# A change to a kernel

A Trainium2 kernel in Tile for eight cores. Each change is traced through the code before it is run; then its result is given, and at the end why.

## The inputs

From the reference program:

~~~python
D_MODEL = 1024
BATCH = 1
SEQ = 2048
DEPTH = 1
D_MIX = D_MODEL
D_LRU = D_MIX // 2
LRU_HEADS = 8
LRU_HEAD_DIM = D_LRU // LRU_HEADS
CONV_WIDTH = 4
LRU_C = 8.0
D_GLA = D_MIX - D_LRU
GLA_HEADS = 4
GLA_DV = D_GLA // GLA_HEADS
GLA_DK = GLA_DV // 2
GLA_GATE_RANK = 16
GLA_GATE_NORM = 16.0
GLA_CHUNK = 64
N_GROUPS = 4
EXPERTS_PER_GROUP = 8
N_EXPERTS = N_GROUPS * EXPERTS_PER_GROUP
TOP_K = 2
D_EXPERT = D_MODEL // 2
MOE_BLOCK = 256
D_IN_PROJ = 2 * D_LRU + 2 * GLA_HEADS * GLA_DK + 2 * D_GLA + GLA_GATE_RANK
EPS = 1e-6
kernel_name = "hybrid_rglru_gla_hmoe_adaln"
_drawn_inputs = setup_float32
def setup_float32(seed: int = 0) -> dict:
    key = jax.random.key(0)
    ks = jax.random.split(key, 32)
    f32 = jnp.float32
    L = DEPTH
    qk = GLA_HEADS * GLA_DK
    def nrm(k, shape, scale):
        return jax.random.normal(k, shape, f32) * scale
    a_c = jax.random.uniform(ks[14], (L, D_LRU), f32, 0.9, 0.999)
    a_base = a_c ** (1.0 / LRU_C)
    lru_lambda = jnp.log(a_base) - jnp.log1p(-a_base)
    return {
        "x": nrm(ks[0], (BATCH, SEQ, D_MODEL), 1.0),
        "c": nrm(ks[1], (BATCH, D_MODEL), 1.0),
        "w_ada": nrm(ks[2], (L, D_MODEL, 6 * D_MODEL), D_MODEL ** -0.5),
        "b_ada": nrm(ks[3], (L, 6 * D_MODEL), 0.02),
        "g_mix": 1.0 + nrm(ks[4], (L, D_MODEL), 0.1),
        "g_ffn": 1.0 + nrm(ks[5], (L, D_MODEL), 0.1),
        "g_final": 1.0 + nrm(ks[6], (D_MODEL,), 0.1),
        "w_in": nrm(ks[7], (L, D_MODEL, D_IN_PROJ), D_MODEL ** -0.5),
        "conv_w": nrm(ks[8], (L, CONV_WIDTH, D_LRU), CONV_WIDTH ** -0.5),
        "conv_b": nrm(ks[9], (L, D_LRU), 0.02),
        "lru_wr": nrm(ks[10], (L, LRU_HEADS, LRU_HEAD_DIM, LRU_HEAD_DIM), LRU_HEAD_DIM ** -0.5),
        "lru_br": nrm(ks[11], (L, D_LRU), 0.02),
        "lru_wi": nrm(ks[12], (L, LRU_HEADS, LRU_HEAD_DIM, LRU_HEAD_DIM), LRU_HEAD_DIM ** -0.5),
        "lru_bi": nrm(ks[13], (L, D_LRU), 0.02),
        "lru_lambda": lru_lambda,
        "gla_wa2": nrm(ks[15], (L, GLA_GATE_RANK, qk), GLA_GATE_RANK ** -0.5),
        "gla_ba": nrm(ks[16], (L, qk), 0.02),
        "gla_gnorm": 1.0 + nrm(ks[17], (L, GLA_DV), 0.1),
        "w_out": nrm(ks[18], (L, D_MIX, D_MODEL), D_MIX ** -0.5),
        "w_coarse": nrm(ks[19], (L, D_MODEL, N_GROUPS), D_MODEL ** -0.5),
        "b_coarse": nrm(ks[20], (L, N_GROUPS), 0.01),
        "w_fine": nrm(ks[21], (L, D_MODEL, N_EXPERTS), D_MODEL ** -0.5),
        "b_fine": nrm(ks[22], (L, N_EXPERTS), 0.01),
        "w_gate": nrm(ks[23], (L, N_EXPERTS, D_MODEL, D_EXPERT), D_MODEL ** -0.5),
        "w_up": nrm(ks[24], (L, N_EXPERTS, D_MODEL, D_EXPERT), D_MODEL ** -0.5),
        "w_down": nrm(ks[25], (L, N_EXPERTS, D_EXPERT, D_MODEL), D_EXPERT ** -0.5),
    }
def setup_float32(seed=0):
    import zlib
    import numpy as np
    out = dict(_drawn_inputs(seed))
    spreads = {}
    factors = {'lru_br': 7.129, 'lru_bi': 4.157, 'gla_ba': 7.774, 'b_coarse': 24.418, 'b_fine': 18.445}
    for name, (base, spread) in spreads.items():
        noise = np.random.default_rng([zlib.crc32(name.encode()), seed]).standard_normal(out[name].shape)
        drawn = base * np.exp(spread * noise) if base else spread * noise
        out[name] = __import__('jax').numpy.asarray(drawn.astype(out[name].dtype))
    for name, factor in factors.items():
        out[name] = (out[name] * factor).astype(out[name].dtype)
    return out
def setup_inputs():
    return {k: jnp.asarray(v).astype(jnp.bfloat16) for k, v in setup_float32(0).items()}
~~~

## The kernel

This version passes the check below. Parts that the changes do not touch are left out, as marked.

~~~python
import numpy as np
import ml_dtypes
from concourse import mybir
import concourse.bass as bass
import concourse.tile as tile
from concourse.replica_groups import get_cc_xor_peer_info
F32 = mybir.dt.float32
BF = mybir.dt.bfloat16
U32 = mybir.dt.uint32
I32 = mybir.dt.int32
ALL = ("core_a", "core_b", "hbm")
G = [list(range(8))]
OP = mybir.AluOpType
ACT = mybir.ActivationFunctionType
AX = mybir.AxisListType
# ... lines 16 to 22 left out
def kernel(tc, ins, outs):
    nc = tc.nc
    V, A, T, GP, SP = nc.vector, nc.scalar, nc.tensor, nc.gpsimd, nc.sync
    out = outs[0]
    ins = {k: v[(slice(None),) * len(v.shape)] for k, v in ins.items()}
    x = ins["x"][0]
    w_in = ins["w_in"][0].rearrange("(k p) f -> p k f", p=128)
    pid = nc.partition_id()
    table = np.zeros((8, 16), np.float32)
    for r in range(8):
# ... lines 33 to 39 stand in the diff
    cst = np.concatenate([np.eye(128, dtype=np.float32), tri - np.eye(128, dtype=np.float32), tri * blk], 1)
    cst_d = nc.inline_tensor(cst.astype(ml_dtypes.bfloat16))
    seg = np.ones((1, 256), np.float32)
    seg[0, ::64] = 0.0
    from contextlib import ExitStack
    with ExitStack() as es:
        P = es.enter_context(tc.sbuf_pool(name="P", bufs=1))
        D = es.enter_context(tc.tile_pool(name="D", bufs=1, space=bass.MemoryType.DRAM))
# ... lines 48 to 73 left out
        tab = P.tile([128, 16], F32, name="tab")
# ... lines 75 to 84 left out
        SP.dma_start(out=ccol[:], in_=ins["c"].flatten().rearrange("(p o) -> p o", o=1))
        A.dma_start(out=cb[:], in_=cst_d[:, :])
        SP.dma_start(out=wada[:, 0:2048], in_=ins["w_ada"][0, :, 0:2048])
        SP.dma_start(out=xt[:, 0], in_=x[bass.ds(pid * 256, 128), :])
        A.dma_start(out=xh[:], in_=x[bass.ds(((pid + 7) % 8) * 256 + 252, 4), :])
        SP.dma_start(out=xt[:, 1], in_=x[bass.ds(pid * 256 + 128, 128), :])
        for n, k in names[:8]:
            GP.dma_start(out=vrow[off[n]:off[n] + k, :], in_=ins[n].flatten().rearrange("(a p) -> a p", p=128))
        A.dma_start(out=tab[:], in_=table_d[bass.ds(pid, 1), :].broadcast_to([128, 16]))
        SP.dma_start(out=win[:, :, 2560:2576], in_=w_in[:, :, 2560:2576])
        SP.dma_start(out=wa2[:], in_=ins["gla_wa2"][0])
        SP.dma_start(out=win[:, :, 0:256], in_=w_in[:, :, 0:256])
        for n, k in names[8:]:
            GP.dma_start(out=vrow[off[n]:off[n] + k, :], in_=ins[n].flatten().rearrange("(a p) -> a p", p=128))
        ones = P.tile([128, 128], BF, name="ones")
        V.memset(ones[:], 1.0)
# ... lines 101 to 106 left out
        iota = P.tile([128, 256], BF, name="iota")
        iotap = P.tile([128, 1], F32, name="iotap")
        pmk = P.tile([1, 4], F32, name="pmk")
        GP.iota(iota[:], pattern=[[1, 256]], base=0, channel_multiplier=0, allow_small_or_imprecise_dtypes=True)
        GP.iota(iotap[:], pattern=[[0, 1]], base=0, channel_multiplier=1, allow_small_or_imprecise_dtypes=True)
# ... lines 112 to 120 left out
        wg_all = ins["w_gate"][0].rearrange("e (k p) f -> p e k f", p=128)
        wu_all = ins["w_up"][0].rearrange("e (k p) f -> p e k f", p=128)
        wd_all = ins["w_down"][0].rearrange("e (k p) f -> p e k f", p=128)
# ... lines 124 to 127 left out
        def after(later, earlier, why):
            tc.add_manual_dep(later.ins, earlier.ins.name, mybir.DependencyInfo(mybir.DependencyClass.Sync, mybir.DependencyReason.DATA), reason=why)
            return later
        sp_last = []
        def spd(dep=None, **kw):
            d_ = SP.dma_start(**kw)
            if sp_last:
                tc.add_manual_dep(d_.ins, sp_last[-1].ins.name, mybir.DependencyInfo(mybir.DependencyClass.NoSync, mybir.DependencyReason.DATA), reason="order")
            if dep is not None:
                after(d_, dep, "pace")
            sp_last.append(d_)
# ... lines 139 to 147 left out
        def warm(pt, n, prev):
            for _ in range(n):
                m_ = T.matmul(pt[:, 0:256], lhsT=ident, rhs=iota[:], start=True, stop=True)
                prev = nosync(m_, prev) if prev is not None else m_
            return prev
        def col(n, i=0, k=1):
            return vec[:, off[n] + i:off[n] + i + k]
        with ExitStack() as ep:
# ... lines 156 to 217 left out
            warm(ps.tile([128, 256], F32, name="pwarm", tag="pm"), 9, pxl)
# ... lines 219 to 228 left out
            for k in range(8):
                src = pxs[k // 2][:, k % 2]
# ... lines 231 to 248 left out
            for a_, b_ in [(256, 512), (1280, 1536), (1536, 2048)]:
                spd(dep=mk1 if first else None, out=win[:, :, a_:b_], in_=w_in[:, :, a_:b_])
                first = False
                if a_ == 256:
                    for bd, nm in ((bdr, "lru_wr"), (bdi, "lru_wi")):
                        src = ins[nm][0].rearrange("(t h) i j -> h i t j", h=2)
# ... lines 255 to 274 left out
        with ExitStack() as ep:
# ... lines 276 to 297 left out
            def lx_gate(t):
                pr = ps.tile([128, 2, 256], F32, name="pr", tag="t")
# ... lines 300 to 318 left out
            for j in range(2):
                pg = ps.tile([128, 256], F32, name="pg", tag="t")
# ... lines 321 to 386 left out
            for a in range(2):
# ... lines 388 to 390 left out
                dst = kkm[:, a].rearrange("p (j q) (b c) -> p j (q b) c", q=2, c=64)[:, :, 0:4:3, :]
# ... lines 392 to 403 left out
            for n in range(4):
                a, hf = n // 2, (n % 2) * 64
# ... lines 406 to 409 left out
            for n in range(4):
                for j in range(2):
                    dst = st[:, n, j] if n < 3 else payo[:, j * 128:(j + 1) * 128]
                    if n == 0:
                        V.tensor_copy(dst, pkv[n % 2][:, (n // 2) * 2 + j])
                    else:
                        V.scalar_tensor_tensor(dst, st[:, n - 1, j], dn[:, j, n:n + 1], pkv[n % 2][:, (n // 2) * 2 + j], op0=OP.mult, op1=OP.add)
# ... lines 417 to 422 left out
            V.tensor_copy(pay[:, 134:138], hl[:, :, 255:256].squeeze(2))
# ... lines 424 to 436 left out
            for j in range(2):
                p = proj(1024 + j * 128, 128)
                for q in range(2):
                    h, qs = 2 * j + q, slice(q * 64, q * 64 + 64)
                    V.scalar_tensor_tensor(qd[qs, h], p[qs, 0:256], 0.125, eb[qs, j], op0=OP.mult, op1=OP.mult)
                    GP.tensor_tensor(qdd[qs, h].rearrange("p (n c) -> p n c", c=64), qd[qs, h].rearrange("p (n c) -> p n c", c=64),
                                     dd[qs, j, 0:4].unsqueeze(2).to_broadcast([64, 4, 64]), op=OP.mult)
# ... lines 444 to 451 left out
            def dv(i_):
                if dvl:
                    nosync(i_, dvl[-1])
                dvl.append(i_)
                return i_
            tpre = nosync(A.preload_act_table_set("exp_and_others"), gy_last)
            dv(mod_sum(16, 48, mall2))
# ... lines 459 to 461 left out
            def g_proj(h):
                gps[h] = proj(2048 + h * 128, 128)
                t_ = nosync(A.activation(gt_[:, h], gps[h][:, 0:256], ACT.Tanh, scale=0.5), tpre if h < 2 else wexp)
                if h < 2:
                    dv(g_gate(h))
                return t_
            g_proj(0)
            sh = [128, 6, 8]
            mk = tab[:, 0:8].unsqueeze(1).to_broadcast(sh)
            lm = M.tile(sh, F32, name="lm")
            cl = M.tile(sh, F32, name="cl")
            wts = M.tile(sh, F32, name="wts")
            dv(V.tensor_tensor(lm[:], payall[:, :, 128:134].rearrange("p r f -> p f r"), mk, op=OP.mult))
            dv(V.tensor_tensor_scan(cl[:].rearrange("p f r -> p (f r)"), sg6[:].rearrange("p f r -> p (f r)"), lm[:].rearrange("p f r -> p (f r)"), 0.0, op0=OP.mult, op1=OP.add))
            dv(V.tensor_tensor(cl[:], cl[:, :, 7:8].to_broadcast(sh), cl[:], op=OP.subtract))
            dv(V.scalar_tensor_tensor(mod[:, 32:40], mod[:, 32:40], 1.0, col("g_ffn", 0, 8), op0=OP.add, op1=OP.mult))
            dv(V.tensor_copy(mhl[:, 0], mod[:, 16:48]))
            dv(V.tensor_tensor(mhl[:, 1], mod[:, 16:48], mhl[:, 0], op=OP.subtract))
# ... lines 480 to 485 left out
            for a in range(2):
                psc = ps.tile([128, 4, 128], F32, name="psc", tag="t")
                for h in range(4):
                    sm_ = T.matmul(psc[:, h], lhsT=kd[:, h // 2, a * 128:(a + 1) * 128], rhs=qd[:, h, a * 128:(a + 1) * 128], start=True, stop=True)
                pscs.append(psc)
                sc_last = sm_
            def mask_sc(a):
                dv(V.tensor_tensor(scm[:, a], pscs[a][:], gmask.unsqueeze(1).to_broadcast([128, 4, 128]), op=OP.mult))
            dv(V.tensor_tensor(wts[:], wts[:], mk, op=OP.mult))
# ... lines 495 to 498 left out
            dv(V.tensor_scalar(sin[:, 0], payb[:, 0, 0:128], wts[:, 0, 0:1], None, op0=OP.mult))
            for r in range(1, 7):
                dst = sin[:, 0] if r < 6 else sinb[:, 0]
                dv(V.scalar_tensor_tensor(dst, payb[:, r, 0:128], wts[:, 0, r:r + 1], sin[:, 0], op0=OP.mult, op1=OP.add))
# ... lines 503 to 507 left out
            GP.tensor_tensor(pr7[:, 0:3], pr7[:, 0:3], pr7[:, 4:7], op=OP.add)
            GP.tensor_tensor(pr7[:, 0:2], pr7[:, 0:2], pr7[:, 2:4], op=OP.add)
            GP.tensor_tensor(sinb[:, 1], pr7[:, 0], pr7[:, 1], op=OP.add)
            dv(V.tensor_tensor(hp[:], wts[:, 2:6, :], payall[:, :, 134:138].rearrange("p r f -> p f r"), op=OP.mult))
            dv(V.tensor_reduce(hin[:], hp[:], axis=AX.X, op=OP.add))
            ewin.close()
            WT = es.enter_context(tc.sbuf_pool(name="WT", bufs=1, side="right", reuse_waits="tile"))
            def wtiles(pool, i):
                return tuple(pool.tile([128, 8, 512], BF, name=f"sw{m}{i}") for m in "gu") + (pool.tile([128, 4, 1024], BF, name=f"swd{i}"),)
            def load_w(dst, src, dep=None):
                d_ = spd(dep=dep, out=dst, in_=src)
                if len(wloads) > 2:
                    after(d_, wloads[-3], "window")
                wloads.append(d_)
            def load_h(dst, src, dep=None):
                n = dst.shape[1] // 2
                for q in range(2):
                    load_w(dst[:, q * n:q * n + n], src[:, q * n:q * n + n], dep)
            wloads = []
            def load_static(i, which, dep=None):
                for q in which:
                    dst, src = sww[i][q], (wg_all, wu_all, wd_all)[q]
                    load_h(dst[:], src[:, bass.ds(pid * 4 + i, 1)].squeeze(1), dep)
            sww = [wtiles(WT, 0), [WT.tile([128, 8, 512], BF, name=f"sw{m}1") for m in "gu"]]
            load_static(0, (0, 1, 2))
            load_static(1, (0,))
            wu1 = wu_all[:, bass.ds(pid * 4 + 1, 1)].squeeze(1)
            load_w(sww[1][1][:, 0:4], wu1[:, 0:4])
            load_w(sww[1][1][:, 4:6], wu1[:, 4:6])
            def mod_rows(i, dst, ps, mm0, c0):
                for hf in range(2):
                    p = ps.tile([128, 4, 128], F32, name="pbc", tag="t")
                    for j in range(4):
                        for q in range(2):
                            mm_ = T.matmul(p[:, j], lhsT=mhl[:, q, i * 8 + hf * 4 + j:i * 8 + hf * 4 + j + 1].to_broadcast([128, 128]), rhs=ident,
# ... lines 543 to 545 left out
                    c_ = A.copy(dst[:, hf * 512:(hf + 1) * 512], p[:].rearrange("p j c -> p (j c)"))
# ... lines 547 to 549 left out
            for i, dst in ((0, gt1bc),):
                mmr, wlast = mod_rows(i, dst, ps, mmr, wlast)
# ... lines 552 to 554 left out
            def out_head(h):
                j = h // 2
                dst = dsts[h]
                for a in range(2):
                    m_ = T.matmul(dst[:, a * 128:(a + 1) * 128], lhsT=vt[:, a, h * 128:(h + 1) * 128], rhs=scm[:, a, h], start=True, stop=False)
                    nosync(m_, mmr)
                    for n in (2 * a, 2 * a + 1):
                        if n > 0:
                            T.matmul(dst[:, n * 64:(n + 1) * 64], lhsT=Lb[:, j, n], rhs=qd[:, h, n * 64:(n + 1) * 64], start=False, stop=False)
                    last_mm[0] = T.matmul(dst[:, a * 128:(a + 1) * 128], lhsT=sinb[:, j], rhs=qdd[:, h, a * 128:(a + 1) * 128], start=False, stop=True)
                nosync(A.activation(osq[:, h], dst, ACT.Square), lnpre)
            def gate_head(h):
                dv(V.tensor_tensor(gs[:, h], gs[:, h], dsts[h], op=OP.mult))
            def lru_out(t):
                dv(V.tensor_tensor_scan(hl[:, t], aa[:, t], u[:, t], hin[:, t:t + 1], op0=OP.mult, op1=OP.add))
                gpm[0] = GP.tensor_tensor(mixin[:, t], hl[:, t], gy[:, t], op=OP.mult)
            def norm_head(h):
                pq = ps.tile([128, 256], F32, name="pq", tag="t")
                pm_ = T.matmul(pq[:], lhsT=ones[:], rhs=osq[:, h], start=True, stop=True)
# ... lines 574 to 576 left out
                dv(V.scalar_tensor_tensor(mixin[:, 4 + h], gs[:, h], gn2[:], ro[:, h], op0=OP.mult, op1=OP.mult))
# ... lines 578 to 582 left out
            warm(pwt, 13, mmr)
# ... lines 584 to 586 left out
            for h in (2, 3):
                dv(g_gate(h))
            for t, h in ((0, None), (1, 0), (2, 1), (3, 2)):
                lru_out(t)
                if h is not None:
# ... lines 592 to 596 left out
        PF = es.enter_context(tc.sbuf_pool(name="PF", bufs=1))
        rec3 = PF.tile([128, 8, 512], BF, name="rec3")
# ... lines 599 to 602 left out
        rall = PB.tile([128, 8, 8], F32, name="rall")
        sel = PF.tile([128, 2, 2, 128], BF, name="sel")
        fold = PF.tile([128, 128], F32, name="fold")
        nosync(GP.memset(sel[:], 0.0), gpm[0])
        for b in range(2):
            for hf in range(2):
                nosync(GP.tensor_copy(sel[:, b, hf, hf * 64:hf * 64 + 64], ident[:, b * 64:b * 64 + 64]), gpm[0])
# ... lines 610 to 629 stand in the diff
            ps = e2s.enter_context(tc.psum_pool(name="ps3", bufs=4, reuse_waits="tile"))
            pw_ = e2s.enter_context(tc.psum_pool(name="pw", bufs=1, reuse_waits="tile"))
            C = e2s.enter_context(tc.sbuf_pool(name="C", bufs=1, side="right"))
            x1 = C.tile([128, 2, 1024], F32, name="x1")
            h2f = C.tile([128, 2, 1024], F32, name="h2f")
            h2hi = C.tile([128, 2, 1024], BF, name="h2hi")
            h2lo = C.tile([128, 2, 1024], BF, name="h2lo")
# ... lines 637 to 641 left out
            pw = [[pw_.tile([128, 512], F32, name=f"pw{a}{hf}") for hf in range(2)] for a in (1, 0)][::-1]
            wm = [None]
            def wout(a, hf, k0, k1):
                for k in range(k0, k1):
                    wm[0] = T.matmul(pw[a][hf][:], lhsT=mixin[:, k, a * 128:(a + 1) * 128], rhs=w_out[:, k, hf * 512:(hf + 1) * 512], start=(k == 0), stop=(k == 7))
            def x1_mul(a, hf):
                sl = slice(hf * 512, (hf + 1) * 512)
                dv(V.tensor_tensor(x1[:, a, sl], pw[a][hf][:], gt1bc[:, sl], op=OP.mult))
            def x1_add(a, hf, E=V):
                sl = slice(hf * 512, (hf + 1) * 512)
                i_ = E.tensor_tensor(x1[:, a, sl], x1[:, a, sl], xt[:, a, sl], op=OP.add)
                if E is V:
                    dv(i_)
                q_ = A.activation(jk[:, sl], x1[:, a, sl], ACT.Square, scale=1.0 / 32, accum_out=ss2[:, a, hf:hf + 1])
                if hf == 1:
                    dv(V.tensor_scalar(rs2[:, a:a + 1], ss2[:, a, 0:1], EPS, None, op0=OP.add))
                return i_, q_
            def stat(a):
                A.activation(rs2[:, a:a + 1], ss2[:, a, 1:2], ACT.Ln, bias=rs2[:, a:a + 1])
                r_ = A.activation(rs2[:, a:a + 1], rs2[:, a:a + 1], ACT.Exp, scale=-0.5)
                rs_last.append(r_)
            rs_last = []
            def norm2(a, hf):
                sl = slice(hf * 512, (hf + 1) * 512)
                dv(V.scalar_tensor_tensor(h2f[:, a, sl], x1[:, a, sl], rs2[:, a:a + 1], g2bc[:, sl], op0=OP.mult, op1=OP.mult))
                dv(V.tensor_tensor(h2f[:, a, sl], h2f[:, a, sl], sh2bc[:, sl], op=OP.add))
# ... lines 668 to 671 left out
            def route(a):
                n = 2 if a else 1
                pts = [ps.tile([128, 8, 128], BF, name=f"pt2{q}", tag="t") for q in range(2)]
                for hf in range(n):
                    w_ = 8 // n
                    sl = slice(hf * w_ * 128, (hf + 1) * w_ * 128)
                    ks = slice(hf * w_, (hf + 1) * w_)
                    if a:
                        dv(V.tensor_tensor(h2lo[:, a, sl], h2f[:, a, sl], h2hi[:, a, sl], op=OP.subtract))
                    else:
                        nosync(GP.tensor_tensor(h2lo[:, a, sl], h2f[:, a, sl], h2hi[:, a, sl], op=OP.subtract), gpa)
                    for q, src in enumerate((h2hi, h2lo)):
                        for k in range(hf * w_, (hf + 1) * w_):
                            T.transpose(pts[q][:, k], src[:, a, k * 128:(k + 1) * 128], ident)
                        if a and q:
                            dv(V.tensor_copy(h2T[q][:, ks], pts[q][:, ks]))
# ... lines 688 to 690 left out
                T.matmul(pl[:], lhsT=ones[0:1, :], rhs=b36[:], start=True, stop=False)
                for q in range(2):
                    for k in range(8):
                        T.matmul(pl[:], lhsT=h2T[q][:, k], rhs=wr36[:, k], start=False, stop=(k == 7 and q == 1))
                V.tensor_copy(lg[:, a], pl[:])
            cc = e2s.enter_context(tc.collective(replica_groups=G, shared_outs=[h_d[:], rall[:]], sems=3))
            for k0 in (0, 4):
                for hf in range(2):
                    wout(0, hf, k0, k0 + 4)
# ... lines 700 to 708 left out
            for hf in range(2):
                wout(1, hf, 0, 8)
# ... lines 711 to 717 left out
            load_w(sww[1][1][:, 6:8], wu1[:, 6:8], nosync(GP.memset(pmk[:, 2:3], 0.0), cc.last_trigger))
# ... lines 719 to 721 left out
            dv(V.tensor_tensor(x1lo[:, 0], x1[:, 0], x1hi[:, 0], op=OP.subtract))
# ... lines 723 to 726 left out
            nosync(GP.tensor_tensor(x1lo[:, 1], x1[:, 1], x1hi[:, 1], op=OP.subtract), cc.last_trigger)
# ... lines 728 to 731 left out
            V.tensor_reduce(cm[:].squeeze(2), lg[:, :, 0:4], axis=AX.X, op=OP.max)
            ce = C.tile([128, 2, 4], F32, name="ce")
            V.tensor_tensor(ce[:], lg[:, :, 0:4], cm[:].to_broadcast([128, 2, 4]), op=OP.subtract)
# ... lines 735 to 739 left out
            V.tensor_reduce(cs_[:], ce[:], axis=AX.X, op=OP.add)
# ... lines 741 to 743 left out
            for a in range(2):
                V.tensor_tensor(fm[:, a].rearrange("p (g e) -> p g e", g=4), lg[:, a, 4:36].rearrange("p (g e) -> p g e", g=4),
                                oh[:, a].unsqueeze(2).to_broadcast([128, 4, 8]), op=OP.add)
# ... lines 747 to 749 left out
            dv = C.tile([128, 2], F32, name="dv")
            V.tensor_tensor(dv[:].unsqueeze(2), mx[:, :, 1:2], mx[:, :, 0:1], op=OP.subtract)
            dv_exp = A.activation(dv[:], dv[:], ACT.Exp)
            den = C.tile([128, 2], F32, name="den")
            den_i = V.scalar_tensor_tensor(den[:], dv[:], 1.0, cs_[:], op0=OP.add, op1=OP.mult)
            V.reciprocal(rt[:, :, 2:3].squeeze(2), den[:])
            rt_last = V.tensor_tensor(rt[:, :, 3:4], rt[:, :, 2:3], dv[:].unsqueeze(2), op=OP.mult)
# ... lines 757 to 762 left out
        with ExitStack() as e3s:
            Q = e3s.enter_context(tc.sbuf_pool(name="Q", bufs=1))
            wk = e3s.enter_context(tc.sbuf_pool(name="wk", bufs=2))
            psm = e3s.enter_context(tc.psum_pool(name="psm", bufs=1))
            pgu = e3s.enter_context(tc.psum_pool(name="pgu", bufs=2))
            pd = e3s.enter_context(tc.psum_pool(name="pd", bufs=2))
            load_static(1, (2,), x1l)
            load_static(2, (0,))
            wu2 = wu_all[:, bass.ds(pid * 4 + 2, 1)].squeeze(1)
            load_w(sww[2][1][:, 0:2], wu2[:, 0:2])
            ra = rall[:].rearrange("p r (a f) -> p (r a) f", a=2)
# ... lines 774 to 781 stand in the diff
                rks = Q.tile(sh, BF, name=f"rks{v}")
                rkf = Q.tile(sh, F32, name=f"rkf{v}")
                rkfs[v] = rkf
                V.tensor_tensor(m1[:], ra[:, :, 0:1].to_broadcast(sh), idb, op=OP.is_equal)
                V.tensor_tensor(m2[:], ra[:, :, 1:2].to_broadcast(sh), idb, op=OP.is_equal)
                V.tensor_tensor(mb[:], m1[:], m2[:], op=OP.add)
# ... lines 788 to 799 stand in the diff
                    V.tensor_scalar(rkf[:, NV:16, 0:1], rkf[:, NV:16, 0:1], -1.0, 1.0, op0=OP.mult, op1=OP.add)
                else:
                    V.scalar_tensor_tensor(rks[:], rkf[:], -1.0, base[:].unsqueeze(1).to_broadcast(sh), op0=OP.add, op1=OP.subtract)
                return rks
            gat = [None, 0, None, None, None]
            gm = Q.tile([1, 8], F32, name="gm")
            eqa = Q.tile([128, 16 - NV, 128], F32, name="eqa")
            mixf = mixin[:].rearrange("p (a k) c -> p a (k c)", a=2)
            gu_last = [None]
            sct = [None]
            dn_last = [None]
            def list_eq(rks, v, i, aft=None):
                eqs = wk.tile([128, 16, 128], BF, name="eqs")
                nv = NV if (v, i) == (0, 0) else 16
                gat[2] = V.tensor_tensor(eqs[:, 0:nv], iota[:, 0:128].unsqueeze(1).to_broadcast([128, nv, 128]),
                                         rks[:, 0:nv, i:i + 1].to_broadcast([128, nv, 128]), op=OP.is_equal)
                if aft is not None:
                    nosync(gat[2], aft)
                for t in range(nv, 16):
                    A.activation(eqa[:, t - nv], iota[:, 0:128], ACT.Abs, bias=rkfs[0][:, t, 0:1])
                for t in range(nv, 16):
                    A.activation(eqs[:, t], eqa[:, t - nv], ACT.Relu, scale=-1.0, bias=1.0)
                return eqs
            def make_list(rks, v, i, s, dep=None, eqs=None):
                if eqs is None:
# ... lines 825 to 831 stand in the diff
                gi = Q.tile([128, 1], U32, name=f"gi{v}{i}{s}")
                si = Q.tile([128, 1], U32, name=f"si{v}{i}{s}")
                A.copy(l[:, 0:5], p[:, 0:5])
                A.activation(gi[:], l[:, 1:2], ACT.Identity, scale=128.0, bias=l[:, 0:1])
                A.activation(l[:, 6:7], l[:, 2:3], ACT.Identity, bias=l[:, 3:4])
                V.scalar_tensor_tensor(l[:, 5:6], l[:, 4:5], -1.0, dummy[:], op0=OP.add, op1=OP.mult)
                V.tensor_tensor(l[:, 5:6], l[:, 5:6], l[:, 0:1], op=OP.add)
                V.scalar_tensor_tensor(si[:], l[:, 1:2], 128.0, l[:, 5:6], op0=OP.mult, op1=OP.add)
                xg = (xt[:, gat[1] % 2], mixf[:, gat[1] % 2])[gat[1] // 2 % 2]
                gat[1] += 1
                gat[0] = GP.indirect_dma_start(out=xg, out_offset=None, in_=h_d[:], in_offset=bass.IndirectOffsetOnAxis(ap=gi[:], axis=0))
                gat[4] = nosync(GP.memset(gm[:], 0.0), gat[0])
                return l, si, xg
            tr_last = [None]
            def trans(lst, xgT, s, first=False, aft=None):
                pt = psm.tile([128, 8, 128], BF, name="pxg")
                for k in range(8):
                    t_ = T.transpose(pt[:, k], lst[2][:, k * 128:(k + 1) * 128], ident)
                    if k == 0 and aft is not None:
                        nosync(t_, aft)
                    tr_last[0] = t_
                if first:
                    for q in range(2):
                        A.copy(xgT[:, 4 * q:4 * q + 4, s * 128:(s + 1) * 128], pt[:, 4 * q:4 * q + 4])
# ... lines 856 to 867 stand in the diff
                        for f in range(fpb):
                            for k in range(8):
                                m_ = T.matmul(p[:, f], lhsT=w[:, k, (f0 + f) * 128:(f0 + f + 1) * 128], rhs=xgT[:, k, 0:128], start=(k == 0), stop=(k == 7))
                                if mid is not None:
                                    nosync(m_, gu_last[0])
                                elif aft is not None and f == k == 0:
                                    nosync(m_, aft)
                                gu_last[0] = m_
                    sg = wk.tile([128, fpb, 128], BF, name="sg", tag="sg")
# ... lines 877 to 889 stand in the diff
                        gu_last[0] = dm_
                    dn_last[0] = dm_
                    sl = slice(hf * 512, (hf + 1) * 512)
                    if spread:
                        yf = wk.tile([128, 512], F32, name="yf")
                        A.activation(yf[:], p[:], ACT.Copy, scale=l[:, 6:7])
                        GP.tensor_tensor(ye[:, sl], yf[:], gt2bc[:, sl], op=OP.mult)
                    else:
                        V.scalar_tensor_tensor(ye[:, sl], p[:], l[:, 6:7], gt2bc[:, sl], op0=OP.mult, op1=OP.mult)
                sc_ = GP.indirect_dma_start(out=y_d[:], out_offset=bass.IndirectOffsetOnAxis(ap=si[:], axis=0), in_=ye[:], in_offset=None,
                                            compute_op=OP.add)
                if mark:
                    sct[0] = nosync(GP.memset(gm[:, 2:3], 0.0), sc_)
            def load_dyn(r, which, dep=None):
# ... lines 904 to 918 stand in the diff
                oh1 = Q.tile(sh, BF, name="oh1")
                oh2 = Q.tile(sh, BF, name="oh2")
                nosync(V.tensor_tensor(oh1[:], io32, ra[:, :, 0:1].to_broadcast(sh), op=OP.is_equal), gat[2])
                oh_last = nosync(V.tensor_tensor(oh2[:], io32, ra[:, :, 1:2].to_broadcast(sh), op=OP.is_equal), gat[2])
                pc = psm.tile([128, 32], F32, name="pc", tag="s")
                for t in range(16):
                    m_ = T.matmul(pc[:], lhsT=ones[:], rhs=oh1[:, t], start=(t == 0), stop=False)
                    if t == 0:
                        nosync(m_, gu_last[0])
                    gu_last[0] = T.matmul(pc[:], lhsT=ones[:], rhs=oh2[:, t], start=False, stop=(t == 15))
                return pc, oh_last
            def plan(pc):
                cnt = Q.tile([128, 32], F32, name="cnt")
                V.tensor_copy(cnt[:], pc[:])
                ov = Q.tile([128, 32, 16], BF, name="ov")
                V.tensor_tensor(ov[:], cnt[:].unsqueeze(2).to_broadcast([128, 32, 16]), thr[:].unsqueeze(1).to_broadcast([128, 32, 16]), op=OP.is_gt)
                nov = Q.tile([128, 32], F32, name="nov")
                V.tensor_reduce(nov[:], ov[:], axis=AX.X, op=OP.add)
# ... lines 937 to 948 stand in the diff
            def pair(r, rko):
                return [make_list(rko, 1, r, 0)]
            def trans2(lst, first=False, aft=None):
                xgT = wk.tile([128, 8, 128], BF, name="xgT")
                for s, l in enumerate(lst):
                    trans(l, xgT, s, first, aft)
                return xgT
            rks = keys(0, None)
            ls = {0: make_list(rks, 0, 0, 0)}
            warm(pgu.tile([128, 256], F32, name="pwarm", tag="pg"), 18, gat[3])
            load_w(sww[2][1][:, 2:4], wu2[:, 2:4], gat[4])
            load_w(sww[2][1][:, 4:8], wu2[:, 4:8])
            load_static(2, (2,))
            load_static(3, (0, 1, 2))
            ls[1] = make_list(rks, 0, 1, 0)
            hids = {}
# ... lines 965 to 1018 stand in the diff
            pf = [ps.tile([128, 512], F32, name=f"pf{q}") for q in range(4)]
            for q in range(4):
                a, b = q // 2, q % 2
                for hf in range(2):
                    for src in (x1hi, x1lo):
                        mm = T.matmul(pf[q][:], lhsT=sel[:, b, hf], rhs=src[:, a, hf * 512:(hf + 1) * 512],
                                      start=(hf == 0 and src is x1hi), stop=False)
            Z = e4s.enter_context(tc.sbuf_pool(name="Z", bufs=1))
            evq = [evs[q // 2][:].rearrange("p a b -> p (a b)")[:, (q % 2) * 4096:(q % 2) * 4096 + 4096].rearrange("p (r d) -> p r d", r=8) for q in range(4)]
            def a2a(q, **kw):
                a, b = q // 2, q % 2
                src = y_d[a * 1024:(a + 1) * 1024, :].rearrange("(s b p) (h d) -> b s h p d", s=8, b=2, h=2)[b]
                cc.remote_dma_broadcast_einops(recs[q].rearrange_multi_partition("(h p) r d -> h p r d", h=2), src,
                                               remote_sem=cc.sems[q], rearrange="R S h p d -> S h p R d", **kw)
            outv = out[0].rearrange("(r q p) (h d) -> q h p r d", r=8, q=4, h=2)
            pwm = ps.tile([128, 256], F32, name="pwarm")
            mm = warm(pwm, 18, mm)
            fins = []
            def total(q):
                cc.wait_inc(cc.sems[q], 16, acquire=[recs[q]])
                p = pf[q]
                for r in range(8):
                    tm_ = T.matmul(p[:], lhsT=ident, rhs=recs[q][:, r], start=False, stop=(r == 7))
                tm_ = warm(pwm, 5, tm_)
# ... lines 1043 to 1047 left out
                nosync(T.matmul(pss[:], lhsT=fold[:], rhs=ss[:], start=True, stop=True), tm_)
# ... lines 1049 to 1055 left out
                fins.append(fin)
            def push(q):
                for arm in tc.SwitchCoreId([mybir.EngineType.Pool, mybir.EngineType.SP]):
                    r = arm.logical % 8
                    if r == 0:
                        for hf in range(2):
                            SP.dma_start(out=outv[q, hf][:, 0], in_=fins[q][hf * 64:hf * 64 + 64, :])
                    else:
                        peer = get_cc_xor_peer_info(arm.logical, r, node_id_4=arm.node_id_4)
                        cc.remote_dma(evq[q][:, r], fins[q][:], remote_sem=cc.sems[4 + q], pid=peer.peer_pid, routing_id=peer.peer_routing_id,
                                      dma_engine_mask=peer.peer_dma_mask, local_sem=cc.sems[10])
            def collect(q):
                for arm in tc.SwitchCoreId([mybir.EngineType.Pool, mybir.EngineType.SP]):
                    if arm.logical % 8 == 0:
# ... lines 1070 to 1073 left out
                        for hf in range(2):
                            SP.dma_start(out=outv[q, hf][:, 1:8], in_=evq[q][hf * 64:hf * 64 + 64, 1:8])
# ... lines 1076 to 1085 left out
            for arm in tc.SwitchCoreId([mybir.EngineType.Pool, mybir.EngineType.SP]):
# ... lines 1087 to 1092 left out
~~~

## The check

Each version is built for the chip and then run in the instruction-level simulator with its race detector on. The run must end, and the outputs must be finite and agree with the reference within bounds. A version can fail by a data race, a semaphore race, a deadlock, NaN or inf, wrong values, a read of memory that it has not written, or a refusal by the build. The simulator fills memory that was never written with NaN and refuses most reads of bytes that still belong to an earlier tile. Tile gives a tile its slot at its first write; tiles of one tag take their slots in the order in which the code first writes them, while other ready work may be reordered; a deadlock over slots is found when the kernel is built.

## Change 1, to the kernel above

~~~diff
--- before.py
+++ after.py
@@ -33,7 +33,7 @@
         table[r, :r] = 1.0
         table[r, 8] = float(r > 0)
         table[r, 9] = r
-        table[r, 10:14] = (r, 8 + r, 15 + r if r else 40, 23 + r)
+        table[r, 10:15] = (r, 8 + r, 16 + (7 - r) // 2, 20 + (7 - r) // 2, 31 - r)
     table_d = nc.inline_tensor(table)
     tri = np.triu(np.ones((128, 128), np.float32))
     blk = np.kron(np.eye(2, dtype=np.float32), np.ones((64, 64), np.float32))
@@ -610,20 +610,21 @@
         GP.tensor_tensor(fold[:], sel[:, 0, 0], sel[:, 0, 1], op=OP.add)
         GP.tensor_tensor(fold[:], fold[:], sel[:, 1, 0], op=OP.add)
         GP.tensor_tensor(fold[:], fold[:], sel[:, 1, 1], op=OP.add)
-        idv = PF.tile([128, 2, 4], F32, name="idv")
-        sid = tab[:, 10:14]
+        NID = (4, 5)
+        idv = [PF.tile([128, n], F32, name=f"idv{n}") for n in NID]
+        sid = tab[:, 10:15]
         dummy = PF.tile([128, 1], F32, name="dummy")
         thr = PF.tile([128, 16], F32, name="thr")
-        vals = PF.tile([128, 2, 16, 4, 5], BF, name="vals")
+        vals = [PF.tile([128, 16, n, 5], BF, name=f"vals{n}") for n in NID]
         def list_consts():
-            dv(V.scalar_tensor_tensor(idv[:, 0], tab[:, 9:10].to_broadcast([128, 4]), 4.0, iota[:, 0:4], op0=OP.mult, op1=OP.add))
+            dv(V.scalar_tensor_tensor(idv[0][:], tab[:, 9:10].to_broadcast([128, 4]), 4.0, iota[:, 0:4], op0=OP.mult, op1=OP.add))
             dv(V.tensor_scalar(dummy[:], iotap[:], 2048.0, -1.0, op0=OP.add, op1=OP.mult))
             dv(V.tensor_scalar(thr[:], iota[:, 0:16], float(S2), float(S1), op0=OP.mult, op1=OP.add))
-            for v in range(2):
-                dv(V.tensor_copy(vals[:, v, :, :, 0], iotap[:].unsqueeze(2).to_broadcast([128, 16, 4])))
+            for n, vl in zip(NID, vals):
+                dv(V.tensor_copy(vl[:, :, :, 0], iotap[:].unsqueeze(2).to_broadcast([128, 16, n])))
                 for a in range(2):
-                    dv(V.tensor_copy(vals[:, v, a:16:2, :, 1], iota[:, a * 8:a * 8 + 8].unsqueeze(2).to_broadcast([128, 8, 4])))
-                dv(V.memset(vals[:, v, :, :, 4:5], 1.0))
+                    dv(V.tensor_copy(vl[:, a:16:2, :, 1], iota[:, a * 8:a * 8 + 8].unsqueeze(2).to_broadcast([128, 8, n])))
+                dv(V.memset(vl[:, :, :, 4:5], 1.0))
         sww[1].append(PB.tile([128, 4, 1024], BF, name="swd1"))
         sww += [wtiles(PB, i) for i in range(2, 4)]
         with ExitStack() as e2s:
@@ -774,8 +775,9 @@
             rkfs = {}
             NV = 13
             def keys(v, base):
-                idb = idv[:, v].unsqueeze(1).to_broadcast([128, 16, 4])
-                sh = [128, 16, 4]
+                nid = NID[v]
+                sh = [128, 16, nid]
+                idb = idv[v][:].unsqueeze(1).to_broadcast(sh)
                 m1 = Q.tile(sh, F32, name=f"m1{v}")
                 m2 = Q.tile(sh, F32, name=f"m2{v}")
                 mb = Q.tile(sh, BF, name=f"mb{v}")
@@ -788,12 +790,12 @@
                 pr = psm.tile(sh, F32, name="prk", tag="s")
                 T.matmul(pr[:], lhsT=trib, rhs=mb[:], start=True, stop=False)
                 for t in range(15):
-                    T.matmul(pr[:, t + 1:16], lhsT=ones[:], rhs=mb[:, t:t + 1].to_broadcast([128, 15 - t, 4]), start=False, stop=(t == 14))
+                    T.matmul(pr[:, t + 1:16], lhsT=ones[:], rhs=mb[:, t:t + 1].to_broadcast([128, 15 - t, nid]), start=False, stop=(t == 14))
                 V.tensor_tensor(m1[:], m1[:], ra[:, :, 2:3].to_broadcast(sh), op=OP.mult)
                 V.tensor_tensor(m2[:], m2[:], ra[:, :, 3:4].to_broadcast(sh), op=OP.mult)
                 V.tensor_tensor(m1[:], m1[:], m2[:], op=OP.add)
-                V.tensor_copy(vals[:, v, :, :, 2], m1[:])
-                V.tensor_tensor(vals[:, v, :, :, 3], m1[:], vals[:, v, :, :, 2], op=OP.subtract)
+                V.tensor_copy(vals[v][:, :, :, 2], m1[:])
+                V.tensor_tensor(vals[v][:, :, :, 3], m1[:], vals[v][:, :, :, 2], op=OP.subtract)
                 V.scalar_tensor_tensor(rkf[:], pr[:], 1.0, mb[:], op0=OP.add, op1=OP.mult)
                 if base is None:
                     V.tensor_scalar(rks[:], rkf[:], -1.0, None, op0=OP.add)
@@ -825,7 +827,7 @@
                     eqs = list_eq(rks, v, i)
                 p = psm.tile([128, 8], F32, name="plist", tag="s")
                 for t in range(16):
-                    gat[3] = T.matmul(p[:, 0:5], lhsT=eqs[:, t], rhs=vals[:, v, t, i, :], start=(t == 0), stop=(t == 15))
+                    gat[3] = T.matmul(p[:, 0:5], lhsT=eqs[:, t], rhs=vals[v][:, t, i, :], start=(t == 0), stop=(t == 15))
                     if t == 0 and dep is not None:
                         nosync(gat[3], dep)
                 l = Q.tile([128, 8], F32, name=f"lst{v}{i}{s}")
@@ -856,12 +858,10 @@
                 else:
                     A.copy(xgT[:, :, s * 128:(s + 1) * 128], pt[:])
             silu_last = [None]
-            def gate_up(xgT, n, wg, wu, mid=None, aft=None):
+            def gate_up(xgT, nf, wg, wu, mid=None, aft=None):
                 hid = wk.tile([128, 4, 128], BF, name="hid")
-                fpb = 4 if mid is None else 2
-                for f0 in range(0, 4, fpb):
-                    if f0 and mid is not None:
-                        mid()
+                fpb = nf
+                for f0 in range(0, nf, fpb):
                     pg = pgu.tile([128, fpb, 128], F32, name="pg_", tag="pg")
                     pu = pgu.tile([128, fpb, 128], F32, name="pu_", tag="pu")
                     for (w, p) in ((wg, pg), (wu, pu)):
@@ -877,13 +877,13 @@
                     silu_last[0] = A.activation(sg[:], pg[:], ACT.Silu)
                     V.tensor_tensor(hid[:, f0:f0 + fpb], sg[:], pu[:], op=OP.mult)
                 return hid
-            def down(lst, s, hid, wd, spread=False, last=False, aft=None, mark=False):
+            def down(lst, s, hid, wd, spread=False, last=False, aft=None, mark=False, nf=4):
                 l, si, _ = lst
                 ye = wk.tile([128, 1024], BF, name="ye")
                 for hf in range(2):
                     p = pd.tile([128, 512], F32, name="pd_")
-                    for f in range(4):
-                        dm_ = T.matmul(p[:], lhsT=hid[:, f, s * 128:(s + 1) * 128], rhs=wd[:, f, hf * 512:(hf + 1) * 512], start=(f == 0), stop=(f == 3))
+                    for f in range(nf):
+                        dm_ = T.matmul(p[:], lhsT=hid[:, f, s * 128:(s + 1) * 128], rhs=wd[:, f, hf * 512:(hf + 1) * 512], start=(f == 0), stop=(f == nf - 1))
                         if f == hf == 0 and aft is not None:
                             nosync(dm_, aft)
                     if last:
@@ -904,15 +904,22 @@
                 if r not in ers:
                     ers[r] = SP.value_load(esi[0:1, r:r + 1], min_val=0, max_val=31)
                 for q in which:
-                    load_h(sww[r % 3][q][:], (wg_all, wu_all, wd_all)[q][:, bass.ds(ers[r], 1)].squeeze(1), dep)
-            def load_part(r, q, h, dep=None):
-                dst = sww[r][q]
-                n = dst.shape[1] // 2
-                load_w(dst[:, h * n:h * n + n], (wg_all, wu_all, wd_all)[q][:, bass.ds(ers[r], 1)].squeeze(1)[:, h * n:h * n + n], dep)
+                    load_h(sww[r % 4][q][:], (wg_all, wu_all, wd_all)[q][:, bass.ds(ers[r], 1)].squeeze(1), dep)
+            def half_w(r):
+                h = r - 2
+                gu = [sww[2][q][:, 4 * h:4 * h + 4].rearrange("p a (b f) -> p (a b) f", b=2) for q in range(2)]
+                return gu + [sww[2][2][:, 2 * h:2 * h + 2]]
+            def load_half(r, which, dep=None):
+                if r not in ers:
+                    ers[r] = SP.value_load(esi[0:1, r:r + 1], min_val=0, max_val=31)
+                for q in which:
+                    src = (wg_all, wu_all, wd_all)[q][:, bass.ds(ers[r], 1)].squeeze(1)
+                    src = src[:, bass.ds(pid % 2 * 2, 2)] if q == 2 else src[:, :, bass.ds(pid % 2 * 256, 256)]
+                    load_w(half_w(r)[q], src, dep)
             ers = {}
-            esi = Q.tile([128, 4], I32, name="esi")
-            need = Q.tile([128, 4], I32, name="need")
-            base = Q.tile([128, 4], F32, name="base")
+            esi = Q.tile([128, 5], I32, name="esi")
+            need = Q.tile([128, 5], I32, name="need")
+            base = Q.tile([128, 5], F32, name="base")
             def count():
                 sh = [128, 16, 32]
                 io32 = iota[:, 0:32].unsqueeze(1).to_broadcast(sh)
@@ -937,12 +944,12 @@
                 pin = Q.tile([128, 32], F32, name="pin")
                 V.tensor_tensor_scan(pin[:], ones[:, 0:32], nov[:], 0.0, op0=OP.mult, op1=OP.add)
                 V.tensor_scalar(need[:], sid, pin[:, 31:32], None, op0=OP.is_lt)
-                le = Q.tile([128, 4, 32], F32, name="le")
-                V.tensor_tensor(le[:], pin[:].unsqueeze(1).to_broadcast([128, 4, 32]), sid.unsqueeze(2).to_broadcast([128, 4, 32]), op=OP.is_le)
-                V.tensor_reduce(idv[:, 1], le[:], axis=AX.X, op=OP.add)
-                V.tensor_scalar(esi[:], idv[:, 1], 31.0, None, op0=OP.min)
-                V.tensor_tensor(le[:], le[:], nov[:].unsqueeze(1).to_broadcast([128, 4, 32]), op=OP.mult)
-                pe = Q.tile([128, 4], F32, name="pe")
+                le = Q.tile([128, 5, 32], F32, name="le")
+                V.tensor_tensor(le[:], pin[:].unsqueeze(1).to_broadcast([128, 5, 32]), sid.unsqueeze(2).to_broadcast([128, 5, 32]), op=OP.is_le)
+                V.tensor_reduce(idv[1][:], le[:], axis=AX.X, op=OP.add)
+                V.tensor_scalar(esi[:], idv[1][:], 31.0, None, op0=OP.min)
+                V.tensor_tensor(le[:], le[:], nov[:].unsqueeze(1).to_broadcast([128, 5, 32]), op=OP.mult)
+                pe = Q.tile([128, 5], F32, name="pe")
                 V.tensor_reduce(pe[:], le[:], axis=AX.X, op=OP.add)
                 V.tensor_tensor(base[:], sid, pe[:], op=OP.subtract)
                 return V.tensor_scalar(base[:], base[:], float(S2), float(S1), op0=OP.mult, op1=OP.add)
@@ -965,54 +972,60 @@
             e2 = list_eq(rks, 0, 2)
             xT = trans2([ls[0]], True)
             ls[2] = make_list(rks, 0, 2, 0, tr_last[0], e2)
-            hids[0] = gate_up(xT, 1, sww[0][0], sww[0][1], aft=gat[3])
+            hids[0] = gate_up(xT, 4, sww[0][0], sww[0][1], aft=gat[3])
             pc, oh_last = count()
             e3 = list_eq(rks, 0, 3, oh_last)
             xT = trans2([ls[1]], True, aft=gu_last[0])
             plan(pc)
             ls[3] = make_list(rks, 0, 3, 0, tr_last[0], e3)
             load_dyn(0, (0, 1), gat[4])
-            hids[1] = gate_up(xT, 1, sww[1][0], sww[1][1], aft=gat[3])
+            hids[1] = gate_up(xT, 4, sww[1][0], sww[1][1], aft=gat[3])
             load_dyn(1, (0, 1))
             xT = trans2([ls[2]], aft=gu_last[0])
             down(ls[0], 0, hids[0], sww[0][2], True, aft=tr_last[0])
             load_dyn(0, (2,))
             rko = keys(1, base)
-            hids[2] = gate_up(xT, 1, sww[2][0], sww[2][1], aft=dn_last[0])
+            hids[2] = gate_up(xT, 4, sww[2][0], sww[2][1], aft=dn_last[0])
             rnd = {0: pair(0, rko)}
             xT = trans2([ls[3]])
             down(ls[1], 0, hids[1], sww[1][2], True, aft=tr_last[0])
             load_dyn(1, (2,))
-            load_dyn(2, (0,))
-            load_part(2, 1, 0)
-            hids[3] = gate_up(xT, 1, sww[3][0], sww[3][1])
+            load_half(2, (0, 1))
+            hids[3] = gate_up(xT, 4, sww[3][0], sww[3][1])
             rnd[1] = pair(1, rko)
             rnd[2] = pair(2, rko)
             xT = trans2(rnd[0])
             down(ls[2], 0, hids[2], sww[2][2], True, aft=tr_last[0])
-            hr = {0: gate_up(xT, 1, sww[0][0], sww[0][1])}
+            hr = {0: gate_up(xT, 4, sww[0][0], sww[0][1])}
             xT = trans2(rnd[1])
             down(ls[3], 0, hids[3], sww[3][2], True, aft=tr_last[0], mark=True)
-            load_part(2, 1, 1, sct[0])
-            load_part(2, 2, 0)
+            load_half(2, (2,), sct[0])
             recs = [sww[3][0][:], sww[3][1][:], sww[3][2][:].rearrange("p f (g d) -> p (f g) d", g=2), rec3[:]]
             cc = eCC.enter_context(tc.collective(replica_groups=G, shared_outs=recs + [evs[0][:], evs[1][:]], sems=11))
-            hr[1] = gate_up(xT, 1, sww[1][0], sww[1][1])
+            hr[1] = gate_up(xT, 4, sww[1][0], sww[1][1])
             xT = trans2(rnd[2])
             down(rnd[0][0], 0, hr[0], sww[0][2], aft=tr_last[0], mark=True)
-            load_part(2, 2, 1, sct[0])
             down(rnd[1][0], 0, hr[1], sww[1][2])
-            nv = [nc.values_load(need[0:1, r:r + 1], min_val=0, max_val=1) for r in (2, 3)]
-            with tc.If(nv[0] > 0) as br:
-                hid = gate_up(xT, 1, sww[2][0], sww[2][1], lambda: None)
-                down(rnd[2][0], 0, hid, sww[2][2], last=True)
+            nv = [nc.values_load(need[0:1, r:r + 1], min_val=0, max_val=1) for r in (2, 3, 4)]
+            def half_round(r, xT):
+                w = half_w(r)
+                hid = gate_up(xT, 2, w[0], w[1], True)
+                down(rnd[r][0], 0, hid, w[2], last=True, nf=2)
+            with tc.If(nv[1] > 0) as br:
+                load_half(3, (0, 1, 2))
+                rnd[3] = pair(3, rko)
+                half_round(2, xT)
+                half_round(3, trans2(rnd[3]))
             with br.Else():
-                warm(pgu.tile([128, 256], F32, name="pwarm", tag="pg"), 56, None)
-            with tc.If(nv[1] > 0):
-                load_dyn(3, (0, 1, 2))
-                lst = pair(3, rko)
+                with tc.If(nv[0] > 0) as br2:
+                    half_round(2, xT)
+                with br2.Else():
+                    warm(pgu.tile([128, 256], F32, name="pwarm", tag="pg"), 36, None)
+            with tc.If(nv[2] > 0):
+                load_dyn(4, (0, 1, 2))
+                lst = pair(4, rko)
                 xgT = trans2(lst)
-                hid = gate_up(xgT, 1, sww[0][0], sww[0][1])
+                hid = gate_up(xgT, 4, sww[0][0], sww[0][1])
                 down(lst[0], 0, hid, sww[0][2])
         with ExitStack() as e4s:
             ps = e4s.enter_context(tc.psum_pool(name="ps5", bufs=1))
~~~

### Trace

1. Hunks in order.
 (a) `table[r, 10:15]`: five slot ids per core instead of four.
 (b) `idv` and `vals` become lists of tiles of width 4 and 5; `sid = tab[:, 10:15]`.
 (c) `keys` uses `nid = NID[v]`; `prk` becomes [128,16,5] for v=1.
 (d) `make_list` reads `vals[v]`.
 (e) `gate_up` takes `nf`; `down` takes `nf=4`.
 (f) `load_dyn` uses `sww[r % 4]`; `half_w` and `load_half` replace `load_part`; `esi`, `need` and `base` have five columns.
 (g) `plan` is widened to 5.
 (h) The tail: round 2 loads halves, an If/Else holds a nested If/Else, and round 4 sits in the last If.

2. Slot table. r=0 gives (0, 8, 19, 23, 31); r=3 gives (3, 11, 18, 22, 28); r=7 gives (7, 15, 16, 20, 24). Columns 10 and 11 cover 0..15 once. Column 12 gives 16 to r=7,6, 17 to r=5,4, 18 to r=3,2 and 19 to r=1,0. Column 13 gives 20..23 to the same pairs, and column 14 covers 24..31 once. The row has 16 columns, so 10:15 fits. Does a pair split or duplicate the work? In each pair one `pid` is even and one odd, and `load_half` picks its half by `pid % 2`. Row `pid` of the table is loaded by `table_d[bass.ds(pid, 1), :]`, so the core number is the same one. Each paired slot gets both halves exactly once.

3. Is half an expert a valid split? The gate source is `src[:, :, bass.ds(pid % 2 * 256, 256)]`: hidden columns 0..255 or 256..511, shape [128,8,256]. The down source is `src[:, bass.ds(pid % 2 * 2, 2)]`: blocks k=0,1 or 2,3 of `"e (k p) f -> p e k f"`, hidden rows 0..255 or 256..511. The halves agree. SiLU and the product act per hidden unit, so the two down products sum to the whole. Each core adds its own into its `y_d`, and `total` sums eight sources into `pf[q]`. The factors `l[:, 6:7]` and `gt2bc` are linear, so applying them twice is right.

4. `half_w` shapes. For r=2, h=0: `sww[2][q][:, 0:4]` is [128,4,512], and `"p a (b f) -> p (a b) f"` with b=2 gives steps 512 and 256, which merge to step 256 with count 8: [128,8,256]. The down part is `[:, 0:2]`, [128,2,1024]. For r=3, h=1: elements 4:8 and 2:4, disjoint from the first. The partition stays in dim 0, as the Trainium skill's SBUF page requires of operands, and the last dim is contiguous. Two run-time offsets (`ers[r]` and `pid % 2`) meet in one DRAM pattern; `ers[r]` and other expressions of `pid` are already used as `bass.ds` offsets on SP DMAs here. Whether the builder sums two on one pattern is not shown; they are ordinary expressions, so nothing printed forbids it.

5. `gate_up(xT, 2, w[0], w[1], True)`. `fpb = 2`, `range(0, 2, 2)` runs once, and `mid` is only tested for None, so True is not called. `pg_` and `pu_` are [128,2,128] F32, 1 KiB, within one bank. f=0 and 1 read columns 0:128 and 128:256 of the 256-wide weights. `hid` is [128,4,128] and only 0:2 is written. Does `down` read 2:4, unwritten? With `nf=2`, f is 0 and 1, and `stop=(f == nf - 1)` falls on f=1. No unwritten read. Full calls pass nf=4: the loop runs once with fpb 4, the same as before for mid None.

6. Lists. `sh = [128,16,nid]`; `idv[v][:].unsqueeze(1)` is [128,1,nid], which broadcasts. `idv[0]` is written in `list_consts`, `idv[1]` by the `tensor_reduce` in `plan`, before `keys(1, base)`. In `prk`, the first matmul covers 80 columns with start, then t=0 writes rows 1..15 as 15×5 and t=14 writes row 15 with stop. 320 bytes is inside a bank. `vals[1]` columns 0, 1 and 4 are written in `list_consts`, columns 2 and 3 in `keys(1)`; `rhs=vals[v][:, t, i, :]` with i=4 is in range. `rks[:, 0:16, 4:5]` and `base` [128,5] match.

7. `plan`: `le` is [128,5,32], reduced over X to [128,5], in F32. `sid.unsqueeze(2).to_broadcast([128, 5, 32])` fits. `need` and `esi` have indices 0..4, and `values_load` reads 2, 3 and 4. Space grows by 160 bytes in `vals`, 128 in `le` and small amounts elsewhere; the total cannot be formed from the printed lines.

8. Are the branch conditions nested correctly? `nv[1]` means slot 20+j is below the total, which implies 16+j is. The first branch therefore runs rounds 2 and 3 rightly. `nv[2]` means a slot of 24 or more is needed, which implies both others. With `nv[1]` zero, the inner If handles round 2 alone. No round is skipped or run without need.

9. Weight overwrites. `load_half(2, (0, 1))` writes `sww[2][0/1][:, 0:4]` after `hids[2]` is computed from them in program order; `load_half(2, (2,), sct[0])` comes after `down(ls[2])`. `load_half(3)` writes the other halves after the same readers. `recs` take `sww[3]`, and its last reader is `down(ls[3], ...)`. `load_dyn(4)` goes to 4 % 4 = 0, and the code uses `sww[0]`, last read by `down(rnd[0][0], ...)`. Rounds 0 and 1 keep 0 and 1. All of these are tile accesses, which Tile orders.

10. Gather buffers by `gat[1]`: static lists 0..3 take xt0, xt1, mixf0, mixf1; `rnd[0..2]` take xt0, xt1, mixf0; `rnd[3]` takes mixf1, whose list 3 was transposed earlier; round 4 takes xt0, transposed for `rnd[0]`. The counter is advanced by Python whichever branch runs, so no collision appears.

11. Pool slots over branches. `xgT` has two slots: `rnd[2]`'s stays live into both arms, and `rnd[3]`'s takes the one freed by `hr[1]`. Round 4's takes a slot that is free by then: the readers of `rnd[2]`'s all precede it. `hid` has two slots; `hr[0]` and `hr[1]` are consumed by `down` before the If. No cycle.

12. Edges out of conditional blocks. In the inner If, `nosync(m_, gu_last[0])` names a matmul of the other arm, since `last=True` set `gu_last[0] = dm_` there. In the last If, `after(d_, wloads[-3], "window")` names DMAs issued only in the first arm. Could a wait hang when that arm is not taken? The passing code already has a DMA in its first If, the scatter into `y_d`, on which the next scatter and the later reads of `y_d` depend. So synchronized dependencies on a conditional DMA already exist and have to be reconciled at the block's end. The NoSync edge carries no wait, and each If is scheduled as a unit. The manual forms are new here; the printed lines show no failure.

13. Scatter order: rounds 2 and 3 both accumulate into `y_d`. The Trainium skill's DMA page warns that an accumulate beside another access loses writes; Tile's tracking of `y_d` makes the second wait, as for earlier rounds. Padding indices come from `dummy`, one per partition, unchanged.

14. Weighing: no printed line leads to a fault. The residual risks are the builder's handling of edges from one arm to another (H or D) and a tight space total. The riskiest new access is round 3's half weights written into `sww[2]` within the branch; `half_w`'s disjoint ranges and program order after `hids[2]` and `down(ls[2])` close it. The forecast is a pass.

Verdict before the run: it passes the check (chance of passing: 77 in 100).

### Result

The version deadlocked.

~~~text
concourse.bass_interp.DeadlockException: Deadlock detected!
Core 0, ins I-2402, BassTileConditionalBlock from kernel.py::1014 deadlocked waiting for instruction I-2553, InstMatmult from kernel.py::886 to start in instruction I-2402
Core 0, ins I-2646, BassTileConditionalBlock from kernel.py::1024 deadlocked waiting for instruction I-2412, InstDMACopy from kernel.py::133 to complete in instruction I-2646
Core 0, ins I-2646, BassTileConditionalBlock from kernel.py::1024 deadlocked waiting for instruction I-2413, InstDMACopy from kernel.py::133 to complete in instruction I-2646
Core 0, ins I-2646, BassTileConditionalBlock from kernel.py::1024 deadlocked waiting for instruction I-2446, InstMemset from kernel.py::845 to complete in instruction I-2646
Core 0, ins I-2646, BassTileConditionalBlock from kernel.py::1024 deadlocked waiting for instruction I-2557, InstDMACopy from kernel.py::899 to complete in instruction I-2646
Core 0, ins I-2646, BassTileConditionalBlock from kernel.py::1024 deadlocked waiting for instruction I-2608, InstDMACopy from kernel.py::899 to complete in instruction I-2646
Core 0, ins I-2646, BassTileConditionalBlock from kernel.py::1024 deadlocked waiting for instruction I-2596, InstTensorTensor from kernel.py::878 to start in instruction I-2646
Core 0, ins I-2646, BassTileConditionalBlock from kernel.py::1024 deadlocked waiting for instruction I-2552, InstMatmult from kernel.py::886 to start in instruction I-2646
Core 0, ins I-2646, BassTileCo
~~~

## Trying a fix

Step 12 named this edge and let it pass. I-2402 is the If at line 1014. Its wait, on I-2553 of line 886 inside the same block, fits `nosync(m_, gu_last[0])` in the `Else` naming the other arm's matmul. I-2646 (line 1024) queues behind. `wloads` and `sp_last` leak alike.

~~~diff
--- before.py
+++ after.py
@@ -1008,4 +1008,5 @@
             down(rnd[1][0], 0, hr[1], sww[1][2])
             nv = [nc.values_load(need[0:1, r:r + 1], min_val=0, max_val=1) for r in (2, 3, 4)]
+            gu_pre, n_wl, n_sp = gu_last[0], len(wloads), len(sp_last)
             def half_round(r, xT):
                 w = half_w(r)
@@ -1018,4 +1019,6 @@
                 half_round(3, trans2(rnd[3]))
             with br.Else():
+                gu_last[0] = gu_pre
+                del wloads[n_wl:], sp_last[n_sp:]
                 with tc.If(nv[0] > 0) as br2:
                     half_round(2, xT)
~~~

The inner arm's first matmul now names the last matmul issued before the block, which always runs, and round 4's loads name DMAs issued before the block. Only manual ordering is removed across arms; tile accesses remain tracked, so no race should open, and space is unchanged. The remaining risk is what the deadlock hid: dependencies out of the nested If, the scatter of two half rounds, or a late fault in the tail. Chance of passing: 77 in 100.

The patched version passed the check.

The run confirms that the edge between the arms was the deadlock; the patched version was not run on a chip. Restoring `gu_last[0]` cures the fault. "the last matmul issued before the block" is false: `gu_pre` is `hr[1]`'s last gate/up matmul, and two `down` calls follow it. "`wloads` and `sp_last` leak alike" is false too: the Else issues no load, so their edges run from the first arm to the later `If` and never between the arms. The `del` line, not tested alone and so not proven needed, gives up round 4's pacing behind the first arm's loads.

## Why change 1 failed

An `If` is scheduled as one unit, so an order edge from one arm to an instruction of the other makes the block wait for itself. The edge arises in Python: with `last=True`, `down` executes `gu_last[0] = dm_`, and the Else arm is traced next, where `True` as `mid` puts `nosync(m_, gu_last[0])` on every matmul. Before the change the chained call stood in one arm only, and its Else held just `warm(..., 56, None)`.

On a chip. The build stops while the instructions are being ordered, so no program exists and nothing reaches a chip.

The trace in hindsight. Step 12 failed. It found the exact edge, `nosync(m_, gu_last[0])` naming "a matmul of the other arm", then closed it with "The NoSync edge carries no wait, and each If is scheduled as a unit." The second half is the reason it fails: an order edge must still be satisfied while instructions are being ordered. Step 12 also leaned on the passing kernel's scatter inside an `If`, but that dependency runs from an earlier block to a later one, which is a different shape.

Step 5 noted that `mid` is "only tested for None", without following what the test switches on. Comparing `gu_last[0] = dm_` with two calls of `half_round` in opposite arms would have shown it. Step 14 listed edges between arms as a residual risk, yet forecast a pass.

To carry over. When a Python variable that feeds manual order edges is set in one arm of a Tile `If` and read in the other, check what it holds on entering the second arm. An edge, even NoSync, to an instruction of the other arm makes the block wait for itself.
